# A change to a kernel

A Trainium2 kernel in Tile. Each change is traced through the code before it is run; then its result is given, and at the end why.

## The inputs

From the reference program:

~~~python
D_MODEL = 1024
BATCH = 1
SEQ = 512
DEPTH = 1
DEC_BATCH = 8
DEC_SEQ = 1
PAST_LEN = 4096
PAGE_SIZE = 128
PLE_DIM = 256
GDN_HEADS = 8
GDN_DK = 64
GDN_DV = 64
GDN_WIDTH = GDN_HEADS * GDN_DV
GDN_QK_DIM = GDN_HEADS * GDN_DK
CONV_WIDTH = 4
CONV_DIM = 2 * GDN_QK_DIM + GDN_WIDTH
GDN_CHUNK = 64
MLA_HEADS = 8
MLA_NOPE = 64
MLA_ROPE = 32
MLA_VDIM = 64
MLA_QK = MLA_NOPE + MLA_ROPE
MLA_WIDTH = MLA_HEADS * MLA_VDIM
Q_LORA = 384
KV_LORA = 256
ROPE_THETA = 10000.0
ATTN_SCALE = MLA_QK ** -0.5
Q_BLOCK = 128
MIX_WIDTH = GDN_WIDTH + MLA_WIDTH
D_FF = -(-8 * D_MODEL // (3 * 256)) * 256
IN_SPLITS = (CONV_DIM, CONV_DIM + GDN_HEADS, CONV_DIM + 2 * GDN_HEADS,
             CONV_DIM + 2 * GDN_HEADS + GDN_WIDTH,
             CONV_DIM + 2 * GDN_HEADS + GDN_WIDTH + Q_LORA)
IN_DIM = IN_SPLITS[-1] + KV_LORA + MLA_ROPE
EPS = 1e-6
kernel_name = 'hybrid_gdn_mla_parallel_heads_step'
~~~

The reference program's inputs, by name, type and shape:

~~~text
x_prompt: float32 [1, 512, 1024]
x_sample: float32 [8, 1, 1024]
cache_ckv: float32 [1, 320, 128, 256]
cache_krope: float32 [1, 320, 128, 32]
state_gdn: float32 [1, 8, 8, 64, 64]
state_conv: float32 [1, 8, 3, 1536]
page_table: int32 [8, 32]
p_prompt: float32 [1, 1, 512, 256]
p_sample: float32 [1, 8, 1, 256]
g_attn: float32 [1, 1024]
w_in: float32 [1, 1024, 2736]
w_conv: float32 [1, 4, 1536]
gdn_a_log: float32 [1, 8]
gdn_dt_bias: float32 [1, 8]
g_gdn_out: float32 [1, 64]
g_q_a: float32 [1, 384]
w_q_b: float32 [1, 384, 768]
g_q_nope: float32 [1, 64]
g_q_rope: float32 [1, 32]
g_kv_a: float32 [1, 256]
g_k_rope: float32 [1, 32]
w_kv_b: float32 [1, 256, 1024]
g_k_nope: float32 [1, 64]
w_o: float32 [1, 1024, 1024]
g_ffn: float32 [1, 1024]
w_ffn_gate: float32 [1, 1024, 2816]
w_ffn_up: float32 [1, 1024, 2816]
w_ffn_down: float32 [1, 2816, 1024]
g_ple: float32 [1, 1024]
w_ple_gate: float32 [1, 1024, 1024]
w_ple_proj: float32 [1, 256, 1024]
~~~

## The kernel

This version passes the check below. Parts that the changes do not touch are left out, as marked.

~~~python
import numpy as np
from contextlib import ExitStack
import concourse.bass as bass
import concourse.tile as tile
from concourse import mybir
F32 = mybir.dt.float32
F32R = mybir.dt.float32r
I32 = mybir.dt.int32
AF = mybir.ActivationFunctionType
ALU = mybir.AluOpType
AX = mybir.AxisListType
PSUM = bass.MemoryType.PSUM
DRAM = bass.MemoryType.DRAM
P = 128
TC = dict(schedule_with_timeline_sim=True)
D = 1024
SEQ = 512
NB = 8
NT = SEQ + NB
HN = NT // 2
H = 8
DFF = 2816
CONV = 1536
EPS = 1e-6
SCALE = 96 ** -0.5
NEG = -1.0e30
NTL = 33
C_ID, C_MI, C_MS, C_CM = 0, 128, 192, 256
C_COS, C_SIN, C_TRI, C_BLK = 384, 464, 544, 672
C_SEL, C_Z, C_PM, C_MB, C_BO, C_BD, C_PAD, C_S2 = 800, 808, 936, 937, 945, 1073, 1077, 1078
C_W = C_S2 + 512
# ... lines 32 to 59 left out
def kern(tc, I, O, dbg=None, stop=99):
# ... lines 61 to 63 left out
    def pool(name, bufs=1, space=None, side=None):
        kw = dict(name=name, bufs=bufs)
        if side is not None:
            kw["side"] = side
        if space is not None:
            kw["space"] = space
        return tc.tile_pool(**kw)
    def debug(name, ap):
        if dbg is not None:
            dbg(name, ap)
    def f(t):
        return t.bitcast(F32)
    def bc(ap, n):
        ap = ap.unsqueeze(ap.ndim)
        return ap.to_broadcast(list(ap.shape[:-1]) + [n])
# ... lines 79 to 84 left out
        for _ in range(3):
# ... lines 86 to 94 left out
    def load_w(wp, src, k, n, name, bufs_raw=3, tag="w", bufs=2):
        raw = wp.tile([P, k, n], F32, tag=tag + "raw", name=name + "_r", bufs=bufs_raw)
        nc.sync.dma_start(raw, src.rearrange("(k p) n -> p k n", p=P))
        return split_w(wp, raw, k, n, name, tag, bufs)
    def split_w(wp, raw, k, n, name, tag="w", bufs=2):
        hi = wp.tile([P, k, n], F32R, tag=tag + "hi", name=name + "_h", bufs=bufs)
        lo = wp.tile([P, k, n], F32R, tag=tag + "lo", name=name + "_l", bufs=bufs)
        sc.activation(hi, raw, AF.Copy)
        gp.tensor_tensor(out=lo, in0=raw, in1=f(hi), op=ALU.subtract)
        return hi, lo
# ... lines 105 to 111 left out
    def mm2(name):
        return ps_mm.tile([P, 2, 512], F32, tag="mm", name=name)
    def psc(name):
        return ps_c.tile([P, 512], F32, tag="psc", name=name)
    def pss(name):
        return ps_s.tile([P, 512], F32, tag="pss", name=name)
    def psf(q, name):
        return ps_f[q].tile([P, 512], F32, tag=f"psf{q}", name=name)
# ... lines 120 to 123 left out
    kq = stp.tile([P, 2, 4, NT], F32, name="kq")
    oTm = stp.tile([P, 4, NT], F32, name="oTm")
# ... lines 126 to 128 left out
    k_nat = midp.tile([P, 4, 512], F32, name="k_nat")
    v_nat = midp.tile([P, 4, 512], F32, name="v_nat")
    ss_k = midp.tile([P, 4, 8], F32, name="ss_k")
    ss_q = midp.tile([P, 4, 8], F32, name="ss_q")
    ctail = midp.tile([P, 12, 11], F32, name="ctail")
    ysm = midp.tile([P, 12, 8], F32, name="ysm")
    px = ExitStack()
    xp = px.enter_context(pool("xp", side="right"))
    xh = xp.tile([P, 8, NT], F32R, name="xh")
    xl = xp.tile([P, 8, NT], F32R, name="xl")
    rb = xp.tile([P, NT], F32, name="rb")
    rin = xp.tile([P, 5], F32, name="rin")
    wkh = dcp.tile([P, 2, 2, 264], F32R, name="wkh")
    wkl = dcp.tile([P, 2, 2, 264], F32R, name="wkl")
    qah = dcp.tile([P, 2, 2, 8, 4], F32R, name="qah")
    qal = dcp.tile([P, 2, 2, 8, 4], F32R, name="qal")
    bd = dcp.tile([P, 8, 4, 8], F32, name="bd")
    s_new = dcp.tile([P, 8], F32, name="s_new")
    cnew = dcp.tile([NB, 256], F32, name="cnew")
    ab = dcp.tile([P, 5, 16], F32, name="ab")
    idx = dcp.tile([P, 64], I32, name="idx")
    xT_d = dram.tile([P, 8, NT], F32, name="xT_d")
    zs_d = dram.tile([P, 4, NT], F32, name="zs_d")
    q_d = dram.tile([P, 4, 8, 96], F32, name="q_d")
    k_d = dram.tile([P, 4, 8, 96], F32, name="k_d")
    v_d = dram.tile([P, 4, 8, 2, 64], F32, name="v_d")
# ... lines 155 to 157 left out
    natB = m0.tile([P, 5, 304], F32, name="natB")
    natA = m0.tile([P, 5, 384], F32, name="natA")
# ... lines 160 to 164 left out
    warm = keep.tile([P, 1], F32, name="warm")
    gp.memset(warm, 0.0)
    sc.activation(warm, warm, AF.Copy)
    cst = keep.tile([P, C_S2], F32, name="cst")
# ... lines 169 to 171 left out
    def load_x(t):
        xn.append(xq.tile([P, D], F32, tag="xn", name=f"xn{t}", bufs=5))
        src = I["x_prompt"][0, t * P:(t + 1) * P, :] if t < 4 else I["x_sample"].rearrange("b o d -> (b o) d")
        nc.sync.dma_start(xn[t] if t < 4 else xn[t][:NB], src)
    R_GF, R_GP, R_GQ, R_GO, R_WC = 0, 8, 16, 19, 20
    NR = R_WC + 48
    rows = nj.tile([NR, P], F32, name="rows")
    ga8 = nj.tile([8, P], F32, name="ga8")
    ga = keep.tile([P, 8], F32, name="ga")
# ... lines 181 to 187 left out
    for lab, n_ in (("B", 304), ("A", 384)):
        wAB[lab] = (nw.tile([P, 8, n_], F32R, name=f"w{lab}_h"), nw.tile([P, 8, n_], F32R, name=f"w{lab}_l"))
    def load_nat(lab, q):
        hi, lo = wAB[lab]
        n_ = hi.shape[-1]
        raw = nx.tile([P, 4, n_], F32, tag="wraw", name=f"w{lab}{q}_r", bufs=2)
# ... lines 194 to 215 left out
    cols = keep.tile([P, NR], F32, name="cols")
# ... lines 217 to 220 left out
    def wtap(i, j):
        return cols[:, R_WC + 12 * j + i:R_WC + 12 * j + i + 1]
    nc.sync.dma_start(cst[:, P:C_S2], I["cst"][:, P:C_S2])
    V_Q, V_KN, V_KR, V_KV, V_AL, V_DT = 0, 96, 160, 192, 448, 456
    vecs = keep.tile([P, 464], F32, name="vecs")
# ... lines 226 to 230 left out
    st = m0.tile([P, 3, 5], F32, name="st")
    st0 = m0.tile([P, 3, 5], F32, name="st0")
    st1 = m0.tile([P, 3, 5], F32, name="st1")
    rst = m0.tile([P, 3, 5], F32, name="rst")
    ve.memset(st, 1.0)
    ssx = m0.tile([P, 5], F32, name="ssx")
    r0 = m0.tile([P, 5], F32, name="r0")
    r1 = m0.tile([P, 5], F32, name="r1")
    ve.memset(ssx, 1.0)
    for t in range(5):
# ... lines 241 to 246 left out
        xg = nx.tile([P, 8, P], F32, tag="xg", name=f"xg{t}", bufs=1)[:, :, :m]
# ... lines 248 to 250 left out
        xr = nx.tile([P, 8, P], F32, tag="junk", name=f"xr{t}", bufs=2)[:, :, :m]
        ve.tensor_copy(xr, p3)
        nc.sync.dma_start(xT_d[:, :, ts_], xr)
    for lab in ("B", "A"):
        for t in range(5) if lab == "A" else ():
            m = P if t < 4 else NB
            junk = nj.tile([P, D], F32, tag="junk2", name=f"junk{t}", bufs=1)
# ... lines 258 to 261 left out
        for t in range(5):
# ... lines 263 to 270 left out
            for q, c0, c1 in parts:
                junk = nj.tile([P, 384], F32, tag="jk", name=f"jk{lab}{t}{q}", bufs=1)
                sc.activation(junk[:m, :c1 - c0], nat[:m, t, c0:c1], AF.Square, accum_out=st[:m, q, t:t + 1])
    prb = mm2("ps_rb")
    for t in range(5):
        n = P if t < 4 else NB
        dg = m0.tile([P, P], F32, tag="dg", name=f"dg{t}", bufs=1)
# ... lines 278 to 284 left out
    ptT = m0.tile([4, 64], I32, name="ptT")
    ptf = m0.tile([4, 64], F32, name="ptf")
# ... lines 287 to 292 left out
    wkT = mb.tile([P, 4, 256], F32, name="wkT")
    qs = mb.tile([NB, 8, 96], F32, name="qs")
    ks = mb.tile([NB, 8, 96], F32, name="ks")
    krn = mb.tile([P, 5, 32], F32, name="krn")
    def to_T(mp, src, K, name, g=None):
        hi = mp.tile([P, K, NT], F32R, name=name + "h")
        lo = mp.tile([P, K, NT], F32R, name=name + "l")
        def split(i_, k, sl):
            if g is None:
                sc.activation(hi[:, k, sl], i_, AF.Copy)
                ve.tensor_tensor(out=lo[:, k, sl], in0=i_, in1=f(hi)[:, k, sl], op=ALU.subtract)
            else:
                gk = cols[:, g + k:g + k + 1]
                sc.activation(hi[:, k, sl], i_, AF.Copy, scale=gk)
                ve.scalar_tensor_tensor(out=lo[:, k, sl], in0=i_, scalar=gk, in1=f(hi)[:, k, sl],
                                        op0=ALU.mult, op1=ALU.subtract)
# ... lines 309 to 321 left out
    def rope(mp, dst, src, t0, n, h, name, m=P):
        cc, ss = (cst[:m, c + 16 * t0:c + 16 * (t0 + n)].rearrange("p (t c) -> p t c", t=n).unsqueeze(2)
                  .to_broadcast([m, n, h, 16]) for c in (C_COS, C_SIN))
        ta, tb, td = (mp.tile([P, 4 * h, 16], F32, tag=f"rope{q}", name=f"{name}{q}", bufs=1)[:m, :n * h]
                      .rearrange("p (t h) c -> p t h c", t=n) for q in range(3))
        x1, x2 = src[:, :, :, 0:16], src[:, :, :, 16:32]
        ve.tensor_tensor(out=ta, in0=x1, in1=cc, op=ALU.mult)
        ve.tensor_tensor(out=tb, in0=x2, in1=ss, op=ALU.mult)
        ve.tensor_tensor(out=td, in0=x1, in1=ss, op=ALU.mult)
        ve.tensor_tensor(out=dst[:, :, :, 0:16], in0=ta, in1=tb, op=ALU.subtract)
        ve.tensor_tensor(out=ta, in0=x2, in1=cc, op=ALU.mult)
        ve.tensor_tensor(out=dst[:, :, :, 16:32], in0=td, in1=ta, op=ALU.add)
    def latent_norm(parts):
        for q, n_ in parts:
            for _ in range(2):
                ve.tensor_tensor(out=st[:, q, :], in0=st[:, q, :], in1=rin, op=ALU.mult)
            rsqrt(rst[:, q, :], st[:, q, :], 1.0 / n_, st0[:, q, :], st1[:, q, :])
            ve.tensor_tensor(out=rst[:, q, :], in0=rst[:, q, :], in1=rin, op=ALU.mult)
    def latent_heads():
# ... lines 341 to 362 left out
        wkc = mk.tile([P, 2, 512], F32, name="wkc")
        wv = mk.tile([P, 2, 512], F32, name="wv")
# ... lines 365 to 370 left out
        wvh, wvl = split_w(mk, wv, 2, 512, "wv", tag="wvs", bufs=1)
        cT = yield from to_T(mk, natB[:, :, 0:256], 2, "cT")
        for j2 in range(2):
            pq = psf(j2, f"ps_wkT{j2}")
# ... lines 375 to 380 left out
        rq = [mb.tile([P, 5, 8], F32, name=f"rq{q}") for q in range(4)]
# ... lines 382 to 384 left out
        for t in range(5):
# ... lines 386 to 395 left out
            kn = mk.tile([P, 8, 96], F32, tag="kn", name=f"kn{t}", bufs=4) if t < 4 else ks
            k3 = ps[:m].rearrange("p (h c) -> p h c", h=8)
            sq = mk.tile([P, 8, 64], F32, tag="sqk", name=f"sqk{t}", bufs=1)
# ... lines 399 to 401 left out
            if t < 4:
# ... lines 403 to 408 left out
                vs = mk.tile([P, 8, 2, 64], F32R, tag="vs", name=f"vs{t}", bufs=1)
# ... lines 410 to 426 left out
        def samples_q():
            st_ = [mq.tile([NB, 768], F32, tag="sq_", name=f"sq_{q}", bufs=1) for q in range(4)]
# ... lines 429 to 437 left out
            qgT = mq.tile([P, 4, 8], F32, name="qgT")
            ve.tensor_copy(qgT, pq[:, :32].rearrange("p (j b) -> p j b", j=4))
            yield
            qabs = mq.tile([P, 2, 2, 8, 4], F32, name="qabs")
# ... lines 442 to 461 left out
            qrT = mq.tile([P, 8, 8], F32, name="qrT")
# ... lines 463 to 471 left out
        for t in range(5):
            m = P if t < 4 else NB
            ve.tensor_scalar(out=natA[:m, t, :], in0=natA[:m, t, :], scalar1=rst[:m, 2, t:t + 1], scalar2=None,
                             op0=ALU.mult)
        qT = yield from to_T(mq, natA, 3, "qaT", R_GQ)
        for hf in range(2):
            w = load_w(mq, I["w_q_b"][0][:, hf * 384:(hf + 1) * 384], 3, 384, f"wqb{hf}", bufs_raw=1, tag="wq", bufs=1)
            qn = mq.tile([P, 4, 4, 96], F32, tag="qn", name=f"qn{hf}", bufs=2)
            qsh = qs[:, hf * 4:(hf + 1) * 4]
            for t in range(5):
                m = P if t < 4 else NB
                ts_ = slice(t * P, t * P + m)
                ps = psf(t % 2, f"ps_q{hf}{t}")
                for k in range(3):
                    for a, b in ((0, 0), (1, 0), (0, 1)):
                        te.matmul(ps[:m, :384], qT[a][:, k, ts_], w[b][:, k, :], start=k == 0 and a + b == 0,
                                  stop=k == 2 and b == 1)
                q3 = ps[:m, :384].rearrange("p (h c) -> p h c", h=4)
                sq = mq.tile([P, 4, 96], F32, tag="sqq", name=f"sqq{hf}{t}", bufs=1)
                sc.activation(sq[:m], q3, AF.Square)
                sc.activation(qn[:, t] if t < 4 else qsh, q3, AF.Copy)
                yield
                ve.tensor_reduce(out=rq[0][:m, t, 0:4], in_=sq[:m, :, 0:64], axis=AX.X, op=ALU.add)
                ve.tensor_reduce(out=rq[0][:m, t, 4:8], in_=sq[:m, :, 64:96], axis=AX.X, op=ALU.add)
            ve.tensor_scalar(out=rq[0][:, :, 4:8], in0=rq[0][:, :, 4:8], scalar1=2.0, scalar2=None, op0=ALU.mult)
            rsqrt(rq[1], rq[0], 1.0 / 64, rq[2], rq[3])
            yield
            for t in (4, 0, 1, 2, 3):
                m = P if t < 4 else NB
                x = qn[:, t] if t < 4 else qsh
                ve.tensor_tensor(out=x[:, :, 0:64], in0=x[:, :, 0:64], in1=bc(rq[1][:m, t, 0:4], 64), op=ALU.mult)
                ve.tensor_tensor(out=x[:, :, 64:96], in0=x[:, :, 64:96], in1=bc(rq[1][:m, t, 4:8], 32), op=ALU.mult)
                gp.tensor_tensor(out=x, in0=x, in1=vecs[:m, V_Q:V_Q + 96].unsqueeze(1).to_broadcast([m, 4, 96]),
                                 op=ALU.mult)
                yield
                if t == 4:
                    rope(mq, qsh[:, :, 64:96].unsqueeze(1), qsh[:, :, 64:96].unsqueeze(1), 4, 1, 4, f"rqs{hf}", NB)
                    if hf:
                        yield from samples_q()
            rope(mq, qn[:, :, :, 64:96], qn[:, :, :, 64:96], 0, 4, 4, f"rq{hf}")
            nc.sync.dma_start(q_d[:, :, hf * 4:(hf + 1) * 4, :], qn)
            yield
        pq_.close()
    pd_ = ExitStack()
    NRAW, NKR = 11, 11
    ckv_rows = I["cache_ckv"].rearrange("o n (r t) c -> (o n r) (t c)", t=4)
    kr_rows = I["cache_krope"].rearrange("o n (r t) c -> (o n r) (t c)", t=4)
    raws, krs, dpool = {}, {}, []
    released = [0]
    early = 2
    kr_early = dcp.tile([P, early, P], F32, name="kr_early")
    def gathers():
        n = early if not dpool else min(NB * 8, NRAW + max(early, released[0]))
        while len(raws) < n:
            G = len(raws)
            if G < early:
                raws[G] = oTm.rearrange("p j t -> p (j t)")[:, G * 1024:(G + 1) * 1024].rearrange("p (t c) -> p t c", t=4)
                krs[G] = kr_early[:, G, :]
            else:
                raws[G] = dpool[1].tile([P, 4, 256], F32, tag="raw", name=f"raw{G}", bufs=NRAW)
                krs[G] = dpool[1].tile([P, P], F32, tag="kr", name=f"kr{G}", bufs=NKR)
            off = bass.IndirectOffsetOnAxis(ap=idx[:, G:G + 1], axis=0)
            with tc.high_priority(1500):
                gp.indirect_dma_start(out=raws[G].rearrange("p t c -> p (t c)"), out_offset=None, in_=ckv_rows,
                                      in_offset=off)
                gp.indirect_dma_start(out=krs[G], out_offset=None, in_=kr_rows, in_offset=off)
    def after_heads():
        pm0.close()
        for q in range(2):
            dpool.append(pd_.enter_context(pool(f"d{q}")))
        dpool.append(pd_.enter_context(pool("d2", 2)))
        gathers()
    wk = px.enter_context(pool("wk", 2, side="right"))
    cv = px.enter_context(pool("cv", 2, side="right"))
    def load_win(i):
        c0 = i * P if i < 12 else CONV + 16 + (i - 12) * P
        return [load_w(wk, w_in[q * 512:(q + 1) * 512, c0:c0 + P], 4, P, f"win{i}{q}", bufs_raw=2, bufs=3) for q in range(2)]
    def project_qkv(tiles):
        conv = iter(())
        for i in tiles:
            w = load_win(i)
            ct = cv.tile([P, NT], F32, tag="ct", name=f"ct{i}")
            for hf in range(2):
                ps = psf(hf, f"ps_in{i}{hf}")
                for q in range(2):
                    for k in range(4):
                        for a, b in ((0, 0), (0, 1), (1, 0)):
                            te.matmul(ps[:, :HN], w[q][a][:, k, :], (xh, xl)[b][:, q * 4 + k, hf * HN:(hf + 1) * HN],
                                      start=q + k + a + b == 0, stop=q + k == 4 and a == 1)
                    if q:
                        sl = slice(hf * HN, (hf + 1) * HN)
                        ve.tensor_tensor(out=ct[:, sl], in0=ps[:, :HN], in1=rb[:, sl], op=ALU.mult)
                    next(conv, None)
                    yield
            for _ in conv:
                pass
            conv = convolve(i, ct, psf(0, f"ps_n{i}"))
        for _ in conv:
            yield
    def convolve(i, ct, pn):
        sc.activation(ctail[:, i, :], ct[:, NT - 11:NT], AF.Copy)
        y = cv.tile([P, SEQ], F32, tag="y", name=f"y{i}")
        sc.activation(y, ct[:, :SEQ], AF.Copy, scale=wtap(i, 3))
        for j in (2, 1, 0):
            s = 3 - j
            ve.scalar_tensor_tensor(out=y[:, s:], in0=ct[:, :SEQ - s], scalar=wtap(i, j), in1=y[:, s:],
                                    op0=ALU.mult, op1=ALU.add)
            if j == 1:
                yield
        th = cv.tile([P, NT], F32, tag="th", name=f"th{i}")[:, :SEQ]
        sc.activation(th, y, AF.Tanh)
        yield
        dst = kq[:, 1 - i // 4, i % 4, :SEQ] if i < 8 else y
        ve.scalar_tensor_tensor(out=dst, in0=th, scalar=1.0, in1=y, op0=ALU.add, op1=ALU.mult)
        for t in range(4):
            te.transpose(pn[:, t * P:(t + 1) * P], dst[:, t * P:(t + 1) * P], ident)
        pn4 = pn.rearrange("p (t c) -> p t c", t=4)
        j = i % 4
        if i >= 4:
            sc.activation((k_nat if i < 8 else v_nat)[:, :, j * P:(j + 1) * P], pn4, AF.Copy)
        if i < 8:
            sq = cv.tile([P, NT], F32, tag="th", name=f"sqn{i}")[:, :SEQ]
            sc.activation(sq, pn, AF.Square)
            yield
            ve.tensor_reduce(out=(ss_k if i >= 4 else ss_q)[:, :, 2 * j:2 * j + 2],
                             in_=sq.rearrange("p (t h c) -> p t h c", t=4, h=2), axis=AX.X, op=ALU.add)
        yield
    gathers()
    side = latent_heads()
    conv = iter(())
    for i in (4, 12, 5, 13, 6, 14, 7, 15):
        w = load_win(i)
        ps = mm2(f"ps_in{i}")
        for k in range(8):
            for a, b in ((0, 0), (0, 1), (1, 0)):
                for hf in range(2):
                    te.matmul(ps[:, hf, :HN], w[k // 4][a][:, k % 4, :], (xh, xl)[b][:, k, hf * HN:(hf + 1) * HN],
                              start=k == 0 and a + b == 0, stop=k == 7 and a == 1)
            next(side, None)
            next(conv, None)
        ct = cv.tile([P, NT], F32, tag="ct", name=f"ct{i}")
        ve.tensor_tensor(out=ct.rearrange("p (a n) -> p a n", a=2), in0=ps[:, :, :HN], in1=rb2, op=ALU.mult)
        if i < 12:
            conv = convolve(i, ct, psc(f"ps_n{i}"))
            continue
        th = cv.tile([P, NT], F32, tag="th", name=f"thz{i}")
        sc.activation(th, ct, AF.Tanh, scale=0.5)
        ve.scalar_tensor_tensor(out=th, in0=th, scalar=1.0, in1=ct, op0=ALU.add, op1=ALU.mult)
        nc.sync.dma_start(zs_d[:, i - 12, :], th)
    for _ in side:
        pass
    after_heads()
    d0 = dpool[0]
    pw = d0.tile([P, NTL, 32], F32, name="pw")
    ls = d0.tile([P, 4, 32], F32, name="ls")
    olT = d0.tile([P, 2, 8, NB], F32, name="olT")
    gp.memset(pw, 0.0)
    gp.memset(ls, 0.0)
    def prompt_heads():
        mh = mhp[0]
        for h in range(8):
            vv = mh.tile([P, 4, P], F32R, tag="vv", name=f"vv{h}")
            nc.sync.dma_start(f(vv), v_d[:, :, h].rearrange("p t a c -> p t (a c)"))
            parts = []
            for src, lab in ((q_d, "q"), (k_d, "k")):
                nat = mh.tile([P, 4, 96], F32, tag=lab + "n", name=f"{lab}n{h}", bufs=1)
                nc.sync.dma_start(nat, src[:, :, h, :])
                pk = psf(0, f"ps_{lab}T{h}")
                for t in range(4):
                    te.transpose(pk[:96, t * P:(t + 1) * P], nat[:, t, :], ident)
                hi = mh.tile([96, SEQ], F32R, tag=lab + "h", name=f"{lab}Th{h}", bufs=1)
                lo = mh.tile([96, SEQ], F32R, tag=lab + "l", name=f"{lab}Tl{h}", bufs=1)
                sc.activation(hi, pk[:96, :], AF.Copy)
                ve.tensor_tensor(out=lo, in0=pk[:96, :], in1=f(hi), op=ALU.subtract)
                parts.append((hi, lo))
                yield
            Q, K = parts
            off = (0, 512, 896, 1152)
            pth = mh.tile([P, 1280], F32R, tag="pth", name=f"pth{h}", bufs=1)
            ptl = mh.tile([P, 1280], F32R, tag="ptl", name=f"ptl{h}", bufs=1)
            for i in range(4):
                n_ = (i + 1) * P
                qs = slice(i * P, n_)
                s_ = psf(0, f"ps_sc{h}{i}")[:, :n_]
                te.matmul(s_, Q[0][:, qs], K[0][:, :n_], start=True, stop=False)
                te.matmul(s_, Q[0][:, qs], K[1][:, :n_], start=False, stop=False)
                te.matmul(s_, Q[1][:, qs], K[0][:, :n_], start=False, stop=True)
                ve.tensor_tensor(out=s_[:, qs], in0=s_[:, qs], in1=cst[:, C_CM:C_CM + P], op=ALU.add)
                mx = mh.tile([P, 3], F32, tag="mx", name=f"mx{h}{i}", bufs=4)
                ve.tensor_reduce(out=mx[:, 0:1], in_=s_, axis=AX.X, op=ALU.max)
                ve.tensor_scalar(out=mx[:, 0:1], in0=mx[:, 0:1], scalar1=-SCALE, scalar2=None, op0=ALU.mult)
                pe_ = mh.tile([P, SEQ], F32, tag="pe", name=f"pe{h}{i}")
                sc.activation(pe_[:, :n_], s_, AF.Exp, bias=mx[:, 0:1], scale=SCALE, accum_out=mx[:, 1:2])
                yield
                ve.reciprocal(mx[:, 2:3], mx[:, 1:2])
                sc.activation(pe_[:, :n_], pe_[:, :n_], AF.Copy, scale=mx[:, 2:3])
                pt = psf(0, f"ps_pT{h}{i}")
                for j in range(i + 1):
                    te.transpose(pt[:, j * P:(j + 1) * P], pe_[:, j * P:(j + 1) * P], ident)
                for j in range(i + 1):
                    o = slice(off[j] + (i - j) * P, off[j] + (i - j + 1) * P)
                    sc.activation(pth[:, o], pt[:, j * P:(j + 1) * P], AF.Copy)
                    ve.tensor_tensor(out=ptl[:, o], in0=pt[:, j * P:(j + 1) * P], in1=f(pth)[:, o], op=ALU.subtract)
                yield
            acc = psf(0, f"ps_o{h}")
            for j in range(4):
                w_ = SEQ - j * P
                for n2, b in enumerate((pth, ptl)):
                    te.matmul(acc[:, j * P:], vv[:, j, :], b[:, off[j]:off[j] + w_], start=j == 0 and n2 == 0,
                              stop=j == 3 and n2 == 1)
            e = (h % 2) * 64
            o_ = oTm[e:e + 64, h // 2, 0:SEQ]
            sc.activation(o_, acc[64:128, :], AF.Copy)
            ve.tensor_tensor(out=o_, in0=acc[0:64, :], in1=o_, op=ALU.add)
            yield
        if stop == 2:
            debug("oTm", oTm[:, :, 0:512])
    fac_d = dram.tile([48, SEQ], F32, name="fac_d")
    A_d = dram.tile([2, 64, 32, 32], F32, name="A_d")
    T_d = dram.tile([2, 64, 32, 32], F32, name="T_d")
    X_d = dram.tile([64, 32, 32], F32, name="X_d")
    ys_d = dram.tile([NB, 8, 3, 64], F32, name="ys_d")
    gb_d = dram.tile([NB, 8, 2], F32, name="gb_d")
    os_d = dram.tile([NB, 512], F32, name="os_d")
    rn_d = dram.tile([8, NT], F32, name="rn_d")
    def delta_rule():
        pg = ExitStack()
        g0 = pg.enter_context(pool("g0", side="right"))
        qkT = g0.tile([P, 4, 8, 64], F32, name="qkT")
        u12 = g0.tile([P, 4, 8, 32], F32, name="u12")
        egl = g0.tile([P, 4, 8], F32, name="egl")
        c2 = g0.tile([8, 512], F32, name="c2")
        nc.sync.dma_start(c2, I["cst"][0:8, C_S2:C_S2 + 512])
        pgc_ = ExitStack()
        gc_ = pgc_.enter_context(pool("gc_", side="right"))
        hist = gc_.tile([P, 12, 24], F32, name="hist")
        for q in range(3):
            scn = gc_.tile([24, 512], F32, tag="scn", name=f"scn{q}")
            nc.sync.dma_start(scn, I["state_conv"].rearrange("o b j c -> (o b j) c")[:, q * 512:(q + 1) * 512])
            ph = psf(1, f"ps_hist{q}")
            for i in range(4):
                te.transpose(ph[:, i * 24:(i + 1) * 24], scn[:, i * P:(i + 1) * P], ident[:24, :24])
            yield
            ve.tensor_copy(hist[:, q * 4:(q + 1) * 4], ph[:, :96].rearrange("p (i b) -> p i b", b=24))
        wc = cols[:, R_WC:NR].rearrange("p (j i) -> p j i", j=4)
        yh = gc_.tile([P, 12, 8], F32, tag="yh", name="yh")
        yt = gc_.tile([P, 12, 8], F32, tag="yt", name="yt")
        ve.tensor_tensor(out=yh, in0=ctail[:, :, 3:11], in1=bc(wc[:, 3, :], 8), op=ALU.mult)
        h4 = hist.rearrange("p i (b j) -> p i b j", j=3)
        for j in range(3):
            ve.tensor_tensor(out=yt, in0=h4[:, :, :, j], in1=bc(wc[:, j, :], 8), op=ALU.mult)
            ve.tensor_tensor(out=yh, in0=yh, in1=yt, op=ALU.add)
        sc.activation(yt, yh, AF.Tanh)
        ve.scalar_tensor_tensor(out=ysm, in0=yt, scalar=1.0, in1=yh, op0=ALU.add, op1=ALU.mult)
        for q in range(3):
            pc = psf(1, f"ps_ct{q}")
            for i in range(4):
                te.transpose(pc[:11, i * P:(i + 1) * P], ctail[:, q * 4 + i, :], ident)
            ctn = gc_.tile([11, 512], F32, tag="scn", name=f"ctn{q}")
            ve.tensor_copy(ctn, pc[:11, :])
            c_ = slice(q * 512, (q + 1) * 512)
            nc.sync.dma_start(O["conv_state_prompt"][0, 0, :, c_], ctn[0:3, :])
            nc.sync.dma_start(O["conv_state_sample"][0, :, 2, c_], ctn[3:11, :])
        nc.sync.dma_start(O["conv_state_sample"][0, :, 0:2, :], I["state_conv"][0, :, 1:3, :])
        pgc_.close()
        yield
        pg1 = ExitStack()
        g1 = pg1.enter_context(pool("g1", side="right"))
        def g5(name):
            return g1.tile([P, 5, 8], F32, name=name)
# ... lines 742 to 756 left out
        ea = g1.tile([P, 8], F32, name="ea")
# ... lines 758 to 763 left out
        gcl = g1.tile([P, 2, 4, 8], F32, name="gcl")
# ... lines 765 to 771 left out
        rkq, n0, n1 = (g1.tile([P, 2, 4, 8], F32, name=n) for n in ("rkq", "rkq0", "rkq1"))
        sskq = g1.tile([P, 2, 4, 8], F32, name="sskq")
# ... lines 774 to 777 left out
        fac = g1.tile([P, 4, 6, 8], F32, name="fac")
        eg = g1.tile([P, 4, 8], F32, name="eg")
        kd = g1.tile([P, 4, 8], F32, name="kd")
# ... lines 781 to 795 left out
        facT = g1.tile([48, SEQ], F32, tag="ysn", name="facT")
# ... lines 797 to 813 left out
        for t in range(4):
            db = g2.tile([P, 3, 8, 64], F32, tag="db", name=f"db{t}")
# ... lines 816 to 819 left out
            dd = g2.tile([P, 8, 64], F32, tag="dd", name=f"dd{t}")
# ... lines 821 to 824 left out
            ea_ = g2.tile([P, 8, 64], F32, tag="ea_", name=f"ea{t}")
            eq_ = g2.tile([P, 8, 64], F32, tag="eq_", name=f"eq{t}")
# ... lines 827 to 831 left out
            at = g2.tile([P, 8, 64], F32, tag="at", name=f"at{t}")
# ... lines 833 to 852 left out
        for j in range(4):
            bk = g2.tile([P, 3, 8, 64], F32, tag="db", name=f"bk{j}").rearrange("p a h c -> p a (h c)")[:, 0:2]
# ... lines 855 to 860 left out
        ysn = g1.tile([NB, 3, 8, 64], F32, name="ysn_s")
        sj = [g2.tile([P, 8, 64], F32, tag=q, name="sj" + q)[:NB] for q in ("dd", "ea_")]
        sn, sn0, sn1, srn = (g1.tile([NB, 2, 8], F32, name=n) for n in ("sn", "sn0", "sn1", "srn"))
# ... lines 864 to 878 left out
        gbn = g1.tile([NB, 8, 2], F32, name="gbn")
# ... lines 880 to 882 left out
        sqk = g0.tile([P, 2, 64], F32, name="sqk")
        sv = g0.tile([P, 32], F32, name="sv")
        sgb = g0.tile([P, 2], F32, name="sgb")
# ... lines 886 to 895 left out
        St = g3.tile([P, 64, 32], F32, name="St")
# ... lines 897 to 900 left out
        for _ in range(5):
            yield
        big = g3.tile([P, 64, 32], F32, name="big")
        sk = g3.tile([P, 32], F32, name="sk")
# ... lines 905 to 926 left out
        osn = g3.tile([NB, 512], F32, name="osn")
# ... lines 928 to 936 left out
        at_p = gi.tile([P, 32, 32], F32, name="at_p")
        tt_p = gi.tile([P, 32, 32], F32, name="tt_p")
# ... lines 939 to 942 left out
        for j in range(31):
            m, w_ = j + 1, 31 - j
            tmp = gi.tile([P, 256], F32, tag="tmp", name=f"inv{j}", bufs=1)
# ... lines 946 to 951 left out
        tt_x = gi.tile([64, 32, 32], F32, name="tt_x")
# ... lines 953 to 955 left out
        for _ in range(4):
# ... lines 957 to 961 left out
        tts = gs.tile([P, 4, 8, 64], F32, name="tts")
        xt = gb.tile([P, 4, 8, 32], F32, name="xt")
        yT = gb.tile([P, 4, 8, 32], F32, name="yT")
# ... lines 965 to 973 left out
        for _ in range(6):
# ... lines 975 to 1000 left out
        S = gr.tile([P, 4, P], F32, name="S")
        gp.memset(S, 0.0)
        for n in range(8):
# ... lines 1004 to 1006 left out
            if n:
# ... lines 1008 to 1010 left out
                r_ = gr.tile([P, 512], F32, tag="r", name=f"r{n}")
# ... lines 1012 to 1019 left out
            vn = gr.tile([P, 512], F32, tag="vn", name=f"vn{n}")
# ... lines 1021 to 1055 left out
        for j in range(4):
            sq = g4.tile([P, NT], F32, tag="sqo", name=f"sqo{j}")
# ... lines 1058 to 1062 left out
        no, no0, no1, rno = (g4.tile([P, 5, 8], F32, name=n) for n in ("no", "no0", "no1", "rno"))
# ... lines 1064 to 1067 left out
        rnT = g4.tile([8, NT], F32, name="rnT")
# ... lines 1069 to 1076 left out
        go_ = g4.tile([P, 1], F32, name="go_")
        ve.tensor_scalar(out=go_, in0=cols[:, R_GO:R_GO + 1], scalar1=0.5, scalar2=None, op0=ALU.mult)
        for j in range(4):
            yield
            rbo = g4.tile([P, NT], F32, tag="rbo", name=f"rbo{j}")
# ... lines 1082 to 1084 left out
            zs = g4.tile([P, NT], F32, tag="zs", name=f"zs{j}")
# ... lines 1086 to 1095 left out
    def v2(ap):
        return ap.rearrange("p (a n) -> p a n", a=2)
    def proj(name, w, K, mov, ps=None, by_half=False):
        ps = ps or mm2(name)
        o = [ps[hf][:, :HN] for hf in range(2)] if isinstance(ps, list) else [ps[:, hf, :HN] for hf in range(2)]
        for g in ((0,), (1,)) if by_half else ((0, 1),):
            for k in range(K):
                for a, b in ((0, 0), (0, 1), (1, 0)):
                    for hf in g:
                        te.matmul(o[hf], w[a][:, k, :], mov[b][:, k, hf * HN:(hf + 1) * HN],
                                  start=k == 0 and (a, b) == (0, 0), stop=k == K - 1 and a == 1)
        return ps
    def split_mixers():
        ew = pew.enter_context(pool("ew", 2, side="right"))
        eo = po_.enter_context(pool("eo", side="right"))
        wv = eo.tile([P, 2, 512], F32, name="wv2")
        for k in range(2):
            nc.sync.dma_start(wv[:, k, :].rearrange("p (h c) -> p h c", h=8),
                              I["w_kv_b"][0].rearrange("(k p) (h c) -> p k h c", p=P, c=P)[:, k, :, 64:128])
        tail_t["wv"] = wv
        ah = eo.tile([P, 8, NT], F32R, name="ah")
        al = eo.tile([P, 8, NT], F32R, name="al")
        tail_t.update(ew=ew, eo=eo, ah=ah, al=al)
        for k in range(8):
            n_ = NT if k < 4 else SEQ
            sc.activation(ah[:, k, :n_], hT[k][:, :n_], AF.Copy)
            gp.tensor_tensor(out=al[:, k, :n_], in0=hT[k][:, :n_], in1=f(ah)[:, k, :n_], op=ALU.subtract)
            yield
    def project_delta():
        ew, ah, al = (tail_t[q] for q in ("ew", "ah", "al"))
        eo = tail_t["eo"]
        for i in range(8):
            w = load_w(ew, I["w_o"][0][0:512, i * P:(i + 1) * P], 4, P, f"wog{i}", bufs=3)
            ps = [psf(hf, f"ps_wog{i}{hf}") for hf in range(2)]
            for k in range(4):
                for a, b in ((0, 0), (0, 1), (1, 0)):
                    for hf in range(2):
                        te.matmul(ps[hf][:, :HN], w[a][:, k, :], (ah, al)[b][:, k, hf * HN:(hf + 1) * HN],
                                  start=k == 0 and a + b == 0, stop=k == 3 and a == 1)
            xr = eo.tile([P, NT], F32, tag="xr", name=f"xres{i}", bufs=2)
            nc.sync.dma_start(xr, xT_d[:, i, :])
            for hf in range(2):
                ve.tensor_tensor(out=v2(hT[i])[:, hf], in0=ps[hf][:, :HN], in1=v2(xr)[:, hf], op=ALU.add)
            yield
    d2 = dpool[2]
    dr = pd_.enter_context(pool("dr", 2))
    def rotary(b, srp):
        for g0_, n_ in ((0, 3), (3, 3), (6, 2)):
            pr_ = pss(f"ps_kr{b}{g0_}")
            for g in range(n_):
                te.transpose(pr_[:, g * P:(g + 1) * P], krs[b * 8 + g0_ + g], ident)
            krT = dr.tile([P, 3 * P], F32, tag="krT", name=f"krT{b}{g0_}", bufs=1)
            sc.activation(krT[:, :n_ * P], pr_[:, :n_ * P], AF.Copy)
            yield
            for g in range(n_):
                te.matmul(pr_[:, 384 + g * 32:416 + g * 32], krT[:, g * P:(g + 1) * P],
                          bd[:, b].rearrange("p j h -> p (j h)"), start=True, stop=True)
            ve.tensor_copy(srp[:, g0_ * 4:(g0_ + n_) * 4, :],
                           pr_[:, 384:384 + n_ * 32].rearrange("p (j h) -> p j h", h=8))
            yield
    def key_norms(b, q, S_, ssq):
        t8 = slice(q * 8, q * 8 + 8)
        rs, r0, r1 = (dr.tile([P, 8, 8], F32, tag=f"rs{a}", name=f"rs{b}{q}{a}") for a in range(3))
        rsqrt(rs, ssq[:, t8], 1.0 / 64, r0, r1, ve if q == 3 else gp)
        (ve if q == 3 else gp).tensor_tensor(out=S_[:, t8], in0=S_[:, t8], in1=rs, op=ALU.mult)
    def softmax_pv(b, S_, srp):
        ve.tensor_tensor(out=S_[:, 0:32], in0=S_[:, 0:32], in1=srp, op=ALU.add)
        ve.tensor_scalar(out=S_[:, 32, :], in0=s_new, scalar1=cst[:, C_MB + b:C_MB + b + 1], scalar2=None, op0=ALU.add)
        m8 = dr.tile([P, 8], F32, tag="m8", name=f"m8{b}")
        ve.tensor_reduce(out=m8, in_=S_.rearrange("p t h -> p h t"), axis=AX.X, op=ALU.max)
        yield
        pm = pss(f"ps_m{b}")
        te.transpose(pm[:8, :P], m8, ident)
        mx = dr.tile([8, 1], F32, tag="mx8", name=f"mx{b}")
        ve.tensor_reduce(out=mx, in_=pm[:8, :P], axis=AX.X, op=ALU.max)
        d8 = dr.tile([8, 8], F32, tag="d8", name=f"d8{b}")
        ve.tensor_scalar(out=d8, in0=ident[:8, :8], scalar1=mx, scalar2=None, op0=ALU.mult)
        yield
        te.matmul(pm[:, P:P + 8], ones[:8, :], d8, start=True, stop=True)
        ve.tensor_tensor(out=S_, in0=S_, in1=pm[:, P:P + 8].unsqueeze(1).to_broadcast([P, NTL, 8]), op=ALU.subtract)
        yield
        sc.activation(pw[:, :, 0:8], S_, AF.Exp, scale=SCALE)
        ve.tensor_reduce(out=ls[:, 0, 0:8], in_=pw[:, :, 0:8].rearrange("p t h -> p h t"), axis=AX.X, op=ALU.add)
        ve.tensor_copy(ls[:, 1:4, 0:8], ls[:, 0:1, 0:8].to_broadcast([P, 3, 8]))
        yield
        acc = pss(f"ps_pv{b}")
        for i in range(NTL):
            c = i % 4
            o = acc[32 * c:32 * c + 32, 0:256]
            if i < 32:
                te.matmul(o, pw[:, i, :], raws[b * 8 + i // 4][:, i % 4, :], start=i < 4, stop=0 < i - 28 < 4,
                          tile_position=(0, 32 * c))
            else:
                te.matmul(o, pw[:8, 32, :], cnew, start=False, stop=True, tile_position=(0, 0))
            if i % 8 == 7:
                released[0] = b * 8 + i // 4 + 1
                yield
        asb = dr.tile([P, 256], F32, tag="asb", name=f"asb{b}", bufs=1)
        sc.activation(asb, acc[:, 0:256], AF.Copy)
        yield
        po = pss(f"ps_l{b}")
        te.matmul(po[:, 0:1], ls.rearrange("p a h -> p (a h)"), ones[:, 0:1], start=True, stop=True)
        rl = dr.tile([P, 1], F32, tag="rl", name=f"rl{b}")
        ve.tensor_tensor(out=rl, in0=po[:, 0:1], in1=cst[:, C_PAD:C_PAD + 1], op=ALU.add)
        ve.reciprocal(rl, rl)
        sl = dr.tile([P, 8], F32, tag="sl", name=f"sl{b}")
        ve.tensor_scalar(out=sl, in0=cst[:, C_SEL:C_SEL + 8], scalar1=rl, scalar2=None, op0=ALU.mult)
        yield
        for k in range(2):
            te.matmul(po[:, 8 + k * 8:16 + k * 8], asb[:, k * P:(k + 1) * P], sl, start=True, stop=True)
        ve.tensor_copy(olT[:, :, :, b], po[:, 8:24].rearrange("p (k h) -> p k h", k=2))
        yield
    def latents_T(n):
        raw = raws[n // 2]
        pt = psc(f"ps_cT{n}")
        for s in range(2):
            for k in range(2):
                te.transpose(pt[:, (s * 2 + k) * P:(s * 2 + k + 1) * P],
                             raw[:, (n % 2) * 2 + s, k * P:(k + 1) * P], ident)
        hi = d2.tile([P, 4, P], F32R, tag="cth", name=f"cth{n}")
        lo = d2.tile([P, 4, P], F32R, tag="ctl", name=f"ctl{n}")
        p4 = pt.rearrange("p (a c) -> p a c", a=4)
        sc.activation(hi, p4, AF.Copy)
        ve.tensor_tensor(out=lo, in0=p4, in1=f(hi), op=ALU.subtract)
        return hi, lo
    pmh = ExitStack()
    mhp = []
    def mixers():
        yield from project_qkv((0, 1, 2, 3, 8, 9, 10, 11))
        px.close()
        mhp.append(pmh.enter_context(pool("mh", 2, side="right")))
        two = [[delta_rule(), 0.6, 0.0], [prompt_heads(), 0.4, 0.0]]
        while two:
            for g in list(two):
                g[2] += g[1]
                while g[2] >= 1.0:
                    g[2] -= 1.0
                    if next(g[0], two) is two:
                        two.remove(g)
                        break
            yield
        pmh.close()
        mid.close()
        yield from split_mixers()
    filler = mixers() if stop != 4 else iter(())
    soft = iter(())
    pace = 0.0
    cur = None
    for n in range(NB * 16):
        b, i0 = n // 16, (n % 16) * 2
        if i0 == 0:
            c0 = 0 if b % 2 == 0 else 4
            q0 = 0 if b % 2 == 0 else 260
            qo = 0 if b % 2 == 0 else 256
            wo = 4 if b % 2 == 0 else 0
            ve.tensor_copy(wkh[:, :, :, q0:q0 + 4], f(qah)[:, :, :, b, :])
            ve.tensor_copy(wkl[:, :, :, q0:q0 + 4], f(qal)[:, :, :, b, :])
            ssq = d2.tile([P, 32, 8], F32, tag="ssq", name=f"ssq{b}")
            S_ = d2.tile([P, NTL, 8], F32, tag="S_", name=f"S{b}")
            srp = d2.tile([P, 32, 8], F32, tag="srp", name=f"srp{b}")
        gathers()
        if cur is None:
            cur = latents_T(0)
        nxt = latents_T(n + 1) if n + 1 < NB * 16 else None
        if i0 == 0:
            rot = rotary(b, srp)
        for s in range(2):
            i = i0 + s
            pk = mm2(f"ps_K{b}{i}")
            for k in range(2):
                for x, y in ((cur[0], wkh), (cur[0], wkl), (cur[1], wkh)):
                    for hf in range(2):
                        te.matmul(pk[:, hf, :260], x[:, s * 2 + k, :], y[:, k, hf, c0:c0 + 260],
                                  start=k == 0 and x is cur[0] and y is wkh, stop=k == 1 and x is cur[1])
            sq = d2.tile([P, 2, 256], F32, tag="sqk", name=f"sqk{b}{i}")
            sc.activation(sq, pk[:, :, wo:wo + 256], AF.Square)
            sc.activation(S_[:, i, :].rearrange("p (f h) -> p f h", f=2), pk[:, :, qo:qo + 4], AF.Copy)
            ve.tensor_reduce(out=ssq[:, i, :], in_=sq.rearrange("p f (h c) -> p (f h) c", h=4), axis=AX.X, op=ALU.add)
            if i % 8 == 7:
                key_norms(b, i // 8, S_, ssq)
            if i >= 24:
                next(rot, None)
            else:
                next(soft, None)
            pace += 1.1
            while pace >= 1.0:
                next(filler, None)
                pace -= 1.0
        cur = nxt
        if i0 == 30:
            for _ in soft:
                pass
            for _ in rot:
                pass
            soft = softmax_pv(b, S_, srp)
    for _ in filler:
        pass
    for _ in project_delta():
        next(soft, None)
        next(soft, None)
    for _ in soft:
        pass
    ew, ah, al, wv = (tail_t[q] for q in ("ew", "ah", "al", "wv"))
    pov = pss("ps_ov")
    for h in range(8):
        j, e = h // 2, h % 2
        for k in range(2):
            te.matmul(pov[e * 64:(e + 1) * 64, j * 8:(j + 1) * 8], wv[:, k, h * 64:(h + 1) * 64], olT[:, k, h, :],
                      start=k == 0, stop=k == 1)
    ovs = d0.tile([P, 4, NB], F32, name="ovs")
    ve.tensor_copy(ovs, pov[:, :32].rearrange("p (j b) -> p j b", j=4))
    ve.tensor_copy(ah[:, 4:8, SEQ:NT], ovs)
    ve.tensor_tensor(out=al[:, 4:8, SEQ:NT], in0=ovs, in1=f(ah)[:, 4:8, SEQ:NT], op=ALU.subtract)
    if stop == 4:
        debug("oTs", ovs)
    pd_.close()
    pdc.close()
    pt_s = ExitStack()
    e0 = pt_s.enter_context(pool("e0"))
    uh = e0.tile([P, 8, NT], F32R, name="uh")
    ul = e0.tile([P, 8, NT], F32R, name="ul")
    rr, sa = kq[:, 0, 0, :], kq[:, 0, 1, :]
    ex = pt_s.enter_context(pool("ex", 2))
    def norm_input(i, g, hi, lo, first):
        sq = ex.tile([P, NT], F32, tag="sq", name=f"sq{g}{i}")
        if first:
            sc.activation(sa, hT[i], AF.Square)
        else:
            sc.activation(sq, hT[i], AF.Square)
            (ve if i == 7 else gp).tensor_tensor(out=sa, in0=sa, in1=sq, op=ALU.add)
        gk = cols[:, g + i:g + i + 1]
        sc.activation(hi[:, i, :], hT[i], AF.Copy, scale=gk)
        ve.scalar_tensor_tensor(out=lo[:, i, :], in0=hT[i], scalar=gk, in1=f(hi)[:, i, :],
                                op0=ALU.mult, op1=ALU.subtract)
    def norm_scale(name):
        ps = psc("ps_" + name)
        n5, n0, n1 = (ex.tile([P, 5], F32, tag=f"n5{q}", name=f"{name}{q}") for q in range(3))
        ve.memset(n0, 1.0)
        for t in range(5):
            m = P if t < 4 else NB
            te.matmul(ps[:m, t:t + 1], sa[:, t * P:t * P + m], ones[:, 0:1], start=True, stop=True)
        rsqrt(n5, [(n0[:, 0:4], ps[:, 0:4]), (n0[:NB, 4:5], ps[:NB, 4:5])], 1.0 / D, n0, n1)
        dg = kq[:, 0, 2, :SEQ].rearrange("p (t c) -> p t c", t=4)
        dl = kq[:NB, 0, 2, SEQ:]
        ve.tensor_tensor(out=dg, in0=ident.unsqueeze(1).to_broadcast([P, 4, P]), in1=bc(n5[:, 0:4], P), op=ALU.mult)
        ve.tensor_scalar(out=dl, in0=ident[:NB, :NB], scalar1=n5[:NB, 4:5], scalar2=None, op0=ALU.mult)
        pb = pss(f"ps_{name}b")
        te.matmul(pb, ones, kq[:, 0, 2, :SEQ], start=True, stop=True)
        te.matmul(ps[:, 8:16], ones[:NB, :], dl, start=True, stop=True)
# ... lines 1345 to 1368 left out
    fh = ef.tile([P, 22, NT], F32R, name="fh")
    fl = ef.tile([P, 22, NT], F32R, name="fl")
    for i in range(22):
# ... lines 1372 to 1376 left out
        gt = ex.tile([P, NT], F32, tag="gt", name=f"gt{i}")
        th = ex.tile([P, NT], F32, tag="th", name=f"tf{i}")
# ... lines 1379 to 1402 left out
    pe2 = el.tile([P, 5, 256], F32, name="pe2")
    nc.sync.dma_start(pe2[:, 0:4, :], I["p_prompt"][0, 0].rearrange("(t p) c -> p t c", p=P))
    nc.sync.dma_start(pe2[:NB, 4, :], I["p_sample"][0, :, 0, :])
    eh = el.tile([P, 2, NT], F32R, name="eh")
    eL = el.tile([P, 2, NT], F32R, name="eL")
# ... lines 1408 to 1417 left out
    for i in range(8):
# ... lines 1419 to 1431 left out
        gt = ex.tile([P, NT], F32, tag="gt", name=f"ggt{i}")
        th = ex.tile([P, NT], F32, tag="th", name=f"gth{i}")
        yo = el.tile([P, 4, P], F32, tag="yo", name=f"yo{i}", bufs=2)
        py = psc(f"ps_y{i}")
# ... lines 1436 to 1448 left out
        py = pss(f"ps_ys{i}")
        te.transpose(py[:NB, 0:P], gt[:, SEQ:NT], ident)
        yq = el.tile([NB, P], F32, tag="yq", name=f"yq{i}", bufs=2)
# ... lines 1452 to 1458 left out
_INS = ['x_prompt', 'x_sample', 'cache_ckv', 'cache_krope', 'state_gdn', 'state_conv', 'page_table', 'p_prompt',
# ... lines 1460 to 1462 left out
_OUTS = [('y_prompt', (1, 512, 1024)), ('y_sample', (8, 1, 1024)), ('ckv_prompt', (1, 1, 512, 256)),
# ... lines 1464 to 1466 left out
def kernel(**inputs):
    import concourse.bacc as _bacc
    from concourse.bass_utils import run_bass_kernel_spmd as _run
    nc = _bacc.Bacc("TRN2", target_bir_lowering=False, num_devices=1)
    arrays, ins, outs = {}, {}, {}
    for name in _INS:
        a = np.ascontiguousarray(inputs[name])
        arrays[f"in_{name}_dram"] = a
        ins[name] = nc.dram_tensor(f"in_{name}_dram", a.shape, mybir.dt.from_np(a.dtype), kind="ExternalInput").ap()
    a = constants()
    arrays["in_cst_dram"] = a
    ins["cst"] = nc.dram_tensor("in_cst_dram", a.shape, F32, kind="ExternalInput").ap()
    for i, (name, shape) in enumerate(_OUTS):
        outs[name] = nc.dram_tensor(f"out_{i}_dram", shape, F32, kind="ExternalOutput").ap()
# ... lines 1481 to 1485 left out
~~~

## The check

Each version is built for the chip and then run in the instruction-level simulator with its race detector on. The run must end, and the outputs must be finite and agree with the reference within bounds. A version can fail by a data race, a semaphore race, a deadlock, NaN or inf, wrong values, a read of memory that it has not written, or a refusal by the build. The simulator fills memory that was never written with NaN and refuses most reads of bytes that still belong to an earlier tile. Tile gives a tile its slot at its first write; tiles of one tag take their slots in the order in which the code first writes them, while other ready work may be reordered; a deadlock over slots is found when the kernel is built.

## Change 1, to the kernel above

~~~diff
--- before.py
+++ after.py
@@ -599,7 +599,7 @@
     gathers()
     side = latent_heads()
     conv = iter(())
-    for i in (4, 12, 5, 13, 6, 14, 7, 15):
+    for i in (4,12,5,13,6,14,7,15,0,1,2,3):
         w = load_win(i)
         ps = mm2(f"ps_in{i}")
         for k in range(8):
@@ -1221,7 +1221,7 @@
     pmh = ExitStack()
     mhp = []
     def mixers():
-        yield from project_qkv((0, 1, 2, 3, 8, 9, 10, 11))
+        yield from project_qkv((8,9,10,11))
         px.close()
         mhp.append(pmh.enter_context(pool("mh", 2, side="right")))
         two = [[delta_rule(), 0.6, 0.0], [prompt_heads(), 0.4, 0.0]]
~~~

### Trace

1. Hunk 1 extends the first projection loop to `(4,12,5,13,6,14,7,15,0,1,2,3)`. Tiles 0 to 3 now use `mm2` (tag "mm"), `ct`, `psc` and the outer generator `conv`. Hunk 2 shortens `project_qkv` to `(8,9,10,11)`, so the `psf` path no longer handles tiles 0 to 3.

2. Operands of the moved matmuls. `load_win(i)` computes `c0 = i * P` for i < 12, so i = 0..3 reads columns 0..511. It returns two (hi, lo) pairs of [P,4,128]. The loop indexes `w[k // 4][a][:, k % 4, :]` for k = 0..7, which fits. `start=k == 0 and a + b == 0` holds once for each hf, on its own 2 KiB bank of the [P,2,512] tile. `HN` is 284 columns, inside 512. `stop` comes at k = 7, a = 1. Shapes and flags close.

3. Are `xh`, `xl` and `rb2` live there? `px.close()` runs inside `mixers`, after `project_qkv`, so the moved reads come earlier than the close. The scaling `in1=rb2` is the same form already used for tile 4. The line defining `rb2` is left out, but tile 4 reads it at the same point of the program.

4. Does the side generator suffer? `next(side, None)` runs 8 times a tile, now 96 times instead of 64, and `for _ in side: pass` drains whatever is left. The total work is the same, and `after_heads()` still follows the drain. The `side` work closes.

5. Run the `conv` generator by hand. `convolve` has yields at j == 1, after Tanh, after Square (i < 8) and at the end: four for i < 8, so five `next` calls exhaust it. Tile 4 sets `conv = convolve(4, ...)`; tile 12 makes 8 `next` calls and finishes it. Tile 12 takes the z path and leaves `conv` alone. Tile 7's generator is finished during tile 15.

6. New trips. Tile 0: `conv` is already exhausted; after the matmuls it becomes `convolve(0, ...)` and `continue`. Tile 1 calls `next` 8 times, finishing conv 0, then sets conv 1. Tile 2 finishes conv 1. Tile 3 finishes conv 2, then sets `conv = convolve(3, ct, psc("ps_n3"))`, and the loop ends.

7. Who advances conv 3? After the loop come `for _ in side: pass`, `after_heads()` and the main phase. `project_qkv` opens with its own local `conv = iter(())`, so it does not pick up the outer one. The main loop advances `rot`, `soft` and `filler`, never `conv`. A generator body emits nothing until its first `next`, so not one instruction of `convolve(3)` is issued. Previously the last tile was 15, whose 8 calls did that draining.

8. What stays unwritten: `ctail[:, 3, :]` from the first line of `convolve`; `kq[:, 1, 3, :SEQ]`, since `1 - 3 // 4` is 1; and `ss_q[:, :, 6:8]`. No other printed line writes these before the delta rule. Tiles 8 to 11 write `ctail` rows 8..11, `v_nat`, and no part of `ss_q`.

9. Who reads them? In `delta_rule`, `ve.tensor_tensor(out=yh, in0=ctail[:, :, 3:11], ...)` takes all 12 rows, row 3 included. Then `te.transpose(pc[:11, i * P:(i + 1) * P], ctail[:, q * 4 + i, :], ident)` with q = 0, i = 3 reads it again, and `ctn` is stored to `conv_state_prompt` and `conv_state_sample`. These bytes were never written under `ctail`. This is certain on every schedule.

10. Slots on the moved path. `ct` and `th` in `cv` rotate over 2 buffers. `ct` of tile 2 needs the slot of tile 0, whose convolution was emitted in full during tile 1. `th` and `sqn` share a tag in program order. `ct3` is written and merely unread, and `ps_n3` is never written, so it claims no slot. The `w` tags keep 3 buffers with two loads a tile. No cycle of waits appears.

11. Tiles 8 to 11 in `project_qkv`: the internal `for _ in conv: yield` drains tile 11, so the fault is confined to tile 3.

12. Ranking. The unwritten `ctail` row comes first, read in the delta rule's sample convolution; the missing `kq` and `ss_q` parts follow. NaN in the convolution state and y would be its consequence, since unwritten bytes hold NaN, but the read precedes these outputs. The forecast is a read of memory never written, with NaN as the nearest alternative label.

Verdict before the run: it reads memory that it has not written, or goes out of bounds (chance of passing: 3 in 100).

### Result

The version read memory that it had not written, or went out of bounds.

~~~text
RuntimeError: Attempt to read data for sbuf tensor ctail_90 (id: 12) accessed memory that's partially uninitialized
~~~

## Trying a fix

Steps 7 to 9 found this fault: the message's ctail_90 is the `ctail` tile, partially uninitialized because nothing issues `convolve(3)`, so row 3 stays unwritten. The printed message names no row. The last generator must be drained after the first loop, while its pools remain open.

~~~diff
--- before.py
+++ after.py
@@ -619,4 +619,6 @@
         ve.scalar_tensor_tensor(out=th, in0=th, scalar=1.0, in1=ct, op0=ALU.add, op1=ALU.mult)
         nc.sync.dma_start(zs_d[:, i - 12, :], th)
+    for _ in conv:
+        pass
     for _ in side:
         pass
~~~

Draining `conv` issues all of `convolve(3)`, which writes `ctail` row 3, `kq[:, 1, 3, :SEQ]` and `ss_q[:, :, 6:8]` before `delta_rule`. The new risk is the shorter filler: `project_qkv` yields 19 times instead of 35. Head 0 overwrites `oTm` near filler call 47, while `softmax_pv` reads the early `raws` there after call 39. That order survives, so a pass is likely; left-out parts of `delta_rule` keep some doubt. Chance of passing: 90 in 100.

The patched version passed the check.

The run confirms that the added drain ends the failure; the patched version was not run on a chip. It cures the fault and keeps all four tiles moved. It gives up only tile 3's interleaving in the code: no matmul stands between its stages. "must be drained after the first loop" is too strong: a list ending `3, 15` would drain it inside. No other printed generator is left undrained.

## Why change 1 failed

A generator's body emits nothing before its first `next`, and work that nobody advances is missing from the program; the rule comes from the code. Before the change the loop ended on tile 15, whose eight `next(conv, None)` calls exhausted tile 7's generator.

A chip would be harmed: by the code, `conv_state_prompt` and `conv_state_sample` would take stale SBUF, and the `kq` and `ss_q` parts would also be missing (not run).

The trace in hindsight. The forecast before the first run was right, and steps 7 to 9 decided it. Two numbers are false. Step 2: "`HN` is 284 columns"; the code gives NT = 512 + 8 = 520 and `HN = NT // 2` = 260, still inside one bank of 512, so the conclusion stands. Step 10: three buffers hold for `whi` and `wlo` alone; `load_win` passes `bufs_raw=2`, so `wraw` keeps two, as it did for the tiles already in the loop. The recounts of steps 4 and 5 hold: 96 calls against 64, and four yields for i < 8, exhausted by the fifth `next`. The message settles the choice between an unwritten read and NaN in an output. Step 3 leaned on the left-out definition of `rb2`, but tile 4 reads it earlier. Step 11's claim that the fault is confined to tile 3 is borne out: draining that one convolution was enough for the patched version to pass.

To carry over. When a loop that advances a generator gets a new last trip, check who exhausts the generator created on that trip, and who reads the tiles that only its body writes.
